# A change to a kernel

A Trainium2 kernel in Tile for eight cores. Each change is traced through the code before it is run; then its result is given, and at the end why.

## The inputs

From the reference program:

~~~python
D_MODEL = 2048
BATCH = 1
SEQ = 256
DEPTH = 1
CHUNK = 64
HEAD_DIM = 64
D_SSD = D_MODEL
D_RWKV = D_MODEL
D_MIX = D_SSD + D_RWKV
SSD_HEADS = D_SSD // HEAD_DIM
SSD_GROUPS = 4
SSD_HPG = SSD_HEADS // SSD_GROUPS
SSD_STATE = 128
CONV_WIDTH = 4
D_XBC = D_SSD + 2 * SSD_GROUPS * SSD_STATE
RWKV_HEADS = D_RWKV // HEAD_DIM
DECAY_LORA = 96
AAA_LORA = 96
GATE_LORA = 256
D_RWKV_IN = 3 * D_RWKV + DECAY_LORA + AAA_LORA + GATE_LORA
D_IN = D_SSD + D_XBC + SSD_HEADS + D_RWKV_IN
D_FF = -(-8 * D_MODEL // (3 * 256)) * 256
RMS_EPS = 1e-6
GATED_NORM_EPS = 1e-5
GN_EPS = 64e-5
kernel_name = "hymba_style_ssd_rwkv7_hybrid_block"
_first_inputs = setup_float32
_narrow_inputs = setup_float32
~~~

The reference program's inputs, by name, type and shape, before any split over the cores:

~~~text
x: bfloat16 [1, 256, 2048]
norm1_g: bfloat16 [1, 2048]
w_in: bfloat16 [1, 2048, 11744]
ssd_conv_w: bfloat16 [1, 4, 3072]
ssd_conv_b: bfloat16 [1, 3072]
ssd_dt_bias: bfloat16 [1, 32]
ssd_A_log: bfloat16 [1, 32]
ssd_D: bfloat16 [1, 32]
ssd_norm_g: bfloat16 [1, 2048]
rwkv_mu: bfloat16 [1, 6592]
rwkv_w0: bfloat16 [1, 2048]
rwkv_w2: bfloat16 [1, 96, 2048]
rwkv_a0: bfloat16 [1, 2048]
rwkv_a2: bfloat16 [1, 96, 2048]
rwkv_g2: bfloat16 [1, 256, 2048]
rwkv_k_k: bfloat16 [1, 2048]
rwkv_k_a: bfloat16 [1, 2048]
rwkv_r_k: bfloat16 [1, 2048]
rwkv_gn_w: bfloat16 [1, 2048]
rwkv_gn_b: bfloat16 [1, 2048]
w_out: bfloat16 [1, 4096, 2048]
norm2_g: bfloat16 [1, 2048]
w_gate: bfloat16 [1, 2048, 5632]
w_up: bfloat16 [1, 2048, 5632]
w_down: bfloat16 [1, 5632, 2048]
norm_f_g: bfloat16 [2048]
~~~

## The kernel

This version passes the check below. Parts that the changes do not touch are left out, as marked.

~~~python
import numpy as np
import ml_dtypes
import concourse.bass as bass
import concourse.tile as tile
from concourse import mybir
F32 = mybir.dt.float32
BF = mybir.dt.bfloat16
AF = mybir.ActivationFunctionType
OP = mybir.AluOpType
AX = mybir.AxisListType
GROUPS = [list(range(8))]
ALL8 = ("core_a", "core_b", "hbm")
D = 2048
O_Z, O_XS, O_B, O_C, O_DT = 0, 2048, 4096, 4608, 5120
O_R = 5152
O_K, O_V, O_L = O_R + 2048, O_R + 4096, O_R + 6144
DC = 0.6065306597126334
PR_G1, PR_MU, PR_MUL = 0, 8, 11
PR_W0, PR_A0, PR_KK, PR_KA, PR_RK, PR_CBX, PR_CWX, PR_CBB, PR_CWB = 0, 1, 2, 3, 4, 5, 6, 10, 11
def input_shard_spec():
    s8 = (None, ALL8)
    return {
        "ssd_dt_bias": s8, "ssd_A_log": s8, "ssd_D": s8, "ssd_norm_g": s8,
        "rwkv_w0": s8, "rwkv_a0": s8, "rwkv_k_k": s8, "rwkv_k_a": s8, "rwkv_r_k": s8,
        "rwkv_gn_w": s8, "rwkv_gn_b": s8,
        "rwkv_w2": (None, None, ALL8), "rwkv_a2": (None, None, ALL8), "rwkv_g2": (None, None, ALL8),
        "w_gate": (None, None, ALL8), "w_up": (None, None, ALL8), "w_down": (None, ALL8, None),
    }
def _consts():
    i = np.arange(128)
    cols, off = [], {}
    def add(name, a):
        off[name] = (sum(c.shape[1] for c in cols), a.shape[1])
        cols.append(a.astype(np.float32))
# ... lines 35 to 50 left out
    return np.concatenate(cols, axis=1).astype(ml_dtypes.bfloat16), off
def kernel(tc, ins, outs):
    nc = tc.nc
    out = outs[0]
    V, S, G, T, SP = nc.vector, nc.scalar, nc.gpsimd, nc.tensor, nc.sync
# ... lines 56 to 65 left out
    with ExitStack() as es:
# ... lines 67 to 71 left out
        wp = mix_pool.__enter__()
        pA = es.enter_context(tc.psum_pool(name="pA", bufs=4))
        pB = es.enter_context(tc.psum_pool(name="pB", bufs=4))
        def psA(name, shape=(128, 512), dt=F32):
            return pA.tile(list(shape), dt, name=name, tag="a")
        def psB(name, shape=(128, 512), dt=F32):
            return pB.tile(list(shape), dt, name=name, tag="b")
        def st(name, shape, dt=BF):
            return wp.tile(list(shape), dt, name=name)
        def st0(name, shape, dt=BF):
            return p0.tile(list(shape), dt, name=name)
        def stt(tag, name, shape, dt=BF, bufs=2):
            return wp.tile(list(shape), dt, name=name, tag=tag, bufs=bufs)
        def wtile(name, shape, off, dt=BF):
            return wt.tile(list(shape), dt, name=name, offset=off)
        O_WL, O_X, O_XT = 49152, 49152 + 2304, 49152 + 2304 + 8192
        O_LOR, O_CS = O_XT + 8192, O_XT + 12288
        def after(a, b):
            tc.add_manual_dep(a.ins, b.ins.name, mybir.DependencyInfo(mybir.DependencyClass.Sync, mybir.DependencyReason.DATA), reason="pace")
        x = ins["x"]
        x_sb = wtile("x_sb", [128, 2, D], O_X)
        xT = wtile("xT", [128, 16, 256], O_XT)
        SP.dma_start(out=x_sb[:, 0, :], in_=x[0, 0:128, :])
        SP.dma_start(out=x_sb[:, 1, :], in_=x[0, 128:256, :])
        warm = st("warm", [128, 1], F32)
        V.memset(warm[:], 0.0)
        S.activation(warm[:], warm[:], AF.Exp)
        prow, prow2, prow3 = st("prow", [32, 256]), st("prow2", [32, 256]), st("prow3", [32, 256])
        for t in (prow, prow2, prow3):
            V.memset(t[:], 0.0)
        small = st("small", [128, 4])
        V.memset(small[:], 0.0)
        cst = st0("cst", [128, cnp.shape[1]])
        S.dma_start(out=cst[:, 0:130], in_=c_dram[:, 0:130])
        S.dma_start(out=prow[PR_G1:PR_G1 + 8, :], in_=ins["norm1_g"][0, :].rearrange("(r c) -> r c", c=256))
        def C(name):
            o, n = coff[name]
            return cst[:, o:o + n]
        ident = C("ident")
# ... lines 111 to 116 left out
        wL = wtile("wL", [128, 16, 68], O_WL)
        SP.dma_start(out=wL[:, :, 0:64], in_=w_in[:, :, bass.ds(pid * (-64) + (O_L + 384), 64)])
        SP.dma_start(out=wL[:, :, 64:68], in_=w_in[:, :, bass.ds(pid * 4 + O_DT, 4)])
        wreg = {}
        def wload(name, base):
            t = wtile(name, [128, 16, 256], len(wreg) * 8192)
            wreg[name] = t
            ds = []
            for q in range(2):
                ds.append(SP.dma_start(out=t[:, q * 8:(q + 1) * 8, :], in_=w_in[:, q * 8:(q + 1) * 8, bass.ds(pid * 256 + base, 256)]))
            return t, ds
        wK, _ = wload("wK", O_K)
        wR, _ = wload("wR", O_R)
        G.dma_start(out=small[64:68, 0:1], in_=ins["ssd_dt_bias"][0, :].unsqueeze(1))
        G.dma_start(out=small[64:68, 1:2], in_=ins["ssd_A_log"][0, :].unsqueeze(1))
        for r, n in ((PR_W0, "rwkv_w0"), (PR_A0, "rwkv_a0"), (PR_KK, "rwkv_k_k"), (PR_KA, "rwkv_k_a"), (PR_RK, "rwkv_r_k")):
            G.dma_start(out=prow2[r:r + 1, :], in_=ins[n][:, :])
# ... lines 134 to 136 left out
        V.memset(g2p[64:128], 0.0)
        w2, a2_, g2 = ins["rwkv_w2"], ins["rwkv_a2"], ins["rwkv_g2"]
        SP.dma_start(out=w2p[0:32, 0, :], in_=w2[0, 64:96, :])
        SP.dma_start(out=w2p[0:64, 1, :], in_=w2[0, 0:64, :])
        SP.dma_start(out=a2p[0:64, 0, :], in_=a2_[0, 32:96, :])
        SP.dma_start(out=a2p[32:64, 1, :], in_=a2_[0, 0:32, :])
        SP.dma_start(out=prow3[PR_CBX:PR_CBX + 1, :], in_=cb[0:1, bass.ds(pid * 256, 256)])
        SP.dma_start(out=prow3[PR_CWX:PR_CWX + 4, :], in_=cw[0, :, bass.ds(pid * 256, 256)])
        for j, o in ((0, 2048), (1, 2560)):
            SP.dma_start(out=prow3[PR_CBB:PR_CBB + 1, j * 128:(j + 1) * 128], in_=cb[0:1, bass.ds(grp * 128 + o, 128)])
            SP.dma_start(out=prow3[PR_CWB:PR_CWB + 4, j * 128:(j + 1) * 128], in_=cw[0, :, bass.ds(grp * 128 + o, 128)])
        wV, vd = wload("wV", O_V)
        nh = st0("nh", [128, 8], F32)
        V.memset(nh[:], -0.5)
        def rsqrt(dst, src, scale, eps, n):
            V.tensor_scalar(dst, src, scale, eps, op0=OP.mult, op1=OP.add)
            return G.tensor_tensor(dst, dst, nh[:, 0:n], op=OP.pow)
        junk = st0("junk", [128, 256])
        ss = st("ss", [128, 2, 2], F32)
        rs = st("rs", [128, 2], F32)
        sc = st("sc", [128, 1], F32)
        u = x_sb
        xj = xT[:].rearrange("p a b -> p (a b)")
        HD = D // 2
        S.activation(xj[:, 0:HD], x_sb[:, 0, 0:HD], AF.Square, accum_out=ss[:, 0, 0:1])
        V.tensor_tensor_reduce(out=xj[:, HD:D], in0=x_sb[:, 0, HD:], in1=x_sb[:, 0, HD:], scale=1.0, scalar=0.0,
                               op0=OP.mult, op1=OP.add, accum_out=ss[:, 0, 1:2])
        S.activation(xj[:, D:2 * D], x_sb[:, 1, :], AF.Square, accum_out=ss[:, 1, 0:1])
        V.tensor_tensor(sc[:], ss[:, 0, 0:1], ss[:, 0, 1:2], op=OP.add)
        pow0 = rsqrt(rs[:, 0:1], sc[:], 1.0 / D, 1e-6, 1)
        def gset(dst, val):
            after(G.memset(dst, val), pow0)
        pcp = psB("pcp", [128, 2, 32], BF)
        for i in range(2):
            T.transpose(pcp[:, i, :], prow[:, i * 128:(i + 1) * 128], ident[0:32, 0:32])
        pca = st("pca", [128, 2, 32], F32)
        V.tensor_copy(pca[:], pcp[:])
        pda = st("pda", [128, 2, 4], F32)
        V.tensor_scalar(pda[:], pca[:, :, PR_MU:PR_MU + 4], -1.0, 1.0, op0=OP.mult, op1=OP.add)
        for tt in range(2):
# ... lines 177 to 185 left out
            for hf in range(2):
                tp = tps[hf]
                for q in range(2):
# ... lines 189 to 192 left out
                    if na < 4:
                        b0 = q + 2 * na
                        V.tensor_tensor(
                            xT[:, hf * 8 + b0:hf * 8 + 8:2, tt * 128:(tt + 1) * 128], tp[:, b0:8:2, :],
                            pca[:, q, r0 + na:r0 + 4].unsqueeze(2).to_broadcast([128, 4 - na, 128]), op=OP.mult)
        def proj(ps, w, c0, m=128, ks=range(16)):
            for k in ks:
                T.matmul(ps[0:m, :], w[:, k, c0:c0 + m], xT[:, k, :], start=(k == 0), stop=(k == 15))
        def shift_gen(name, w, row, r, pss=None):
            a = stt("sha", name + "_a", [128, 2, 256])
            b = stt("shb", name + "_b", [128, 2, 257])
            V.memset(b[:, :, 0:1], 0.0)
            for i in range(2):
                if pss:
                    ps = pss[i]
                else:
                    ps = psA(name + "ps", [128, 256])
                    proj(ps, w, i * 128, ks=range(8))
                    yield
                    proj(ps, w, i * 128, ks=range(8, 16))
                S.activation(a[:, i, :], ps[:], AF.Copy, scale=pda[:, i, row:row + 1])
                V.tensor_scalar(b[:, i, 1:257], ps[:], pca[:, i, PR_MU + row:PR_MU + row + 1], None, op0=OP.mult)
                V.tensor_tensor(r[:, i, :], a[:, i, :], b[:, i, 0:256], op=OP.add)
                yield
        psL = psA("psL", [128, 256])
        psK = [psA("k0ps", [128, 256]) for _ in range(2)]
        for tt in range(2):
            cols = slice(tt * 128, tt * 128 + 128)
            for ps, w, c0, m in ((psL, wL, 0, 68), (psK[0], wK, 0, 128), (psK[1], wK, 128, 128)):
                for k in range(16):
                    T.matmul(ps[0:m, cols], w[:, k, c0:c0 + m], xT[:, k, cols], start=(k == 0), stop=(k == 15))
        lb = st("lb", [64, 257])
        V.memset(lb[:, 0:1], 0.0)
        V.tensor_scalar(lb[:, 1:257], psL[0:64, :], pca[0:64, 0, PR_MUL:PR_MUL + 1], None, op0=OP.mult)
        lo = st("lo", [64, 256])
        lo_done = V.scalar_tensor_tensor(lo[:], psL[0:64, :], pda[0:64, 0, 3:4], lb[:, 0:256], op0=OP.mult, op1=OP.add)
        lor = wtile("lor", [64, 8, 256], O_LOR)
        with tc.collective(replica_groups=GROUPS, shared_outs=[lor[:]], sems=1, stream="lora") as cc:
            (sem,) = cc.sems
            inc = cc.remote_dma_broadcast_einops(lor[:], lo[:], remote_sem=sem, repeat="R p f -> S p R f")
            cc.wait_inc(sem, inc, acquire=[lor[:]])
        dtt = st("dtt", [128, 256], F32)
        gset(dtt[:], 0.0)
        dsm = st("dsm", [128, 2], F32)
        after(V.tensor_copy(dsm[64:68, :], small[64:68, 0:2]), lo_done)
        S.activation(dsm[64:68, 1:2], dsm[64:68, 1:2], AF.Exp)
        S.activation(dtt[64:68, :], psL[64:68, :], AF.Softplus, bias=dsm[64:68, 0:1])
        S.activation(warm[64:68], dtt[64:68, 0:1], AF.Exp)
        kk0 = st("k0", [128, 2, 256])
        for _ in shift_gen("k0", wK, 1, kk0, psK):
            pass
        after(vd[1], lo_done)
        eo = coff["E0"][0]
        cd = SP.dma_start(out=cst[:, 130:eo], in_=c_dram[:, 130:eo])
        after(cd, lo_done)
        pc = st("pc", [128, 2, 32], F32)
        pd = st("pd", [128, 2, 9], F32)
        hcb = st("hcb", [128, 2, 2], F32)
        def P(i, r):
            return pc[:, i, r:r + 1]
        pcp = psB("pcp2", [128, 2, 32], BF)
        for i in range(2):
            tr = T.transpose(pcp[:, i, :], prow2[:, i * 128:(i + 1) * 128], ident[0:32, 0:32])
            if i == 0:
                after(tr, lo_done)
        V.tensor_copy(pc[:, :, 0:5], pcp[:, :, 0:5])
        V.tensor_scalar(pd[:, :, 4:6], pc[:, :, PR_W0:PR_W0 + 2], 0.5, None, op0=OP.mult)
        V.tensor_scalar(pd[:, :, 6:7], pc[:, :, PR_KA:PR_KA + 1], 0.5, None, op0=OP.mult)
        V.tensor_scalar(pd[:, :, 7:8], pc[:, :, PR_KA:PR_KA + 1], -0.5, 1.0, op0=OP.mult, op1=OP.add)
        kkr, ksq, kp = st("kkr", [128, 2, 256]), st("ksq", [128, 2, 256]), st("kp", [128, 2, 256])
        for i in range(2):
# ... lines 264 to 266 left out
        for tt in range(2):
# ... lines 268 to 277 left out
        late = []
        def ld(dst, src, paced=None):
            d = SP.dma_start(out=dst, in_=src)
            late.append(d)
            after(d, lo_done)
            return d
        wBC = wtile("wBC", [128, 16, 256], len(wreg) * 8192)
# ... lines 285 to 288 left out
        wX, _ = wload("wX", O_XS)
        c32 = st0("c32", [128, 384], F32)
        ld(c32[:], f_dram[:, :])
        def rowb(name, src):
            t = st(name, [128, 256])
            ld(t[:], src.partition_broadcast(128))
            return t
# ... lines 296 to 298 left out
        sng = rowb("sng", ins["ssd_norm_g"][0, :])
# ... lines 300 to 312 left out
        big = list(zd)
        def ldb(dst, src):
            d = SP.dma_start(out=dst, in_=src)
            after(d, big[-2])
            big.append(d)
        wO = st0("wO", [128, 4, D])
        for j in range(4):
            o = (0, 128, 2048, 2176)[j]
            ldb(wO[:, j, :], ins["w_out"][0][bass.ds(pid * 256 + o, 128), :])
        wg = ins["w_gate"][0].rearrange("(k p) c -> p k c", p=128)
        wu = ins["w_up"][0].rearrange("(k p) c -> p k c", p=128)
        wD = [st0("wD%d" % j, [128, D]) for j in range(4)]
        wGU = []
        def load_ffn():
            for q in range(2):
                for j, w in enumerate((wg, wu)):
                    t = wtile("wF%d%d" % (q, j), [128, 8, 704], (q * 2 + j) * 11264)
                    wGU.append(t)
                    for s in range(2):
                        ldb(t[:, s * 4:s * 4 + 4, :], w[:, q * 8 + s * 4:q * 8 + s * 4 + 4, :])
            wD.extend(wtile("wD%d" % j, [128, D], O_XT + (j - 4) * 4096) for j in (4, 5))
            G.memset(wD[5][64:128, :], 0.0)
            for j in range(6):
                n = 128 if j < 5 else 64
                ldb(wD[j][0:n, :], ins["w_down"][0][j * 128:j * 128 + n, :])
        rr, vv = st("r0", [128, 2, 256]), st("v0", [128, 2, 256])
        gR, gV = shift_gen("r0", wR, 0, rr), shift_gen("v0", wV, 2, vv)
        next(gR)
        next(gR)
        thw = wtile("thw", [128, 2, 256], O_CS, F32)
        tha = st("tha", [128, 2, 256])
        pw, pa = psB("pw", [128, 2, 256]), psB("pa", [128, 2, 256])
        cs = wtile("cs", [128, 2, 2, 128], O_CS + 2048, F32)
        rst = st("rst", [128, 4, 128])
        gset(rst[:], 1.0)
        G.memset(rst[:, :, 0:1], 0.0)
# ... lines 349 to 357 left out
        def halves(t, i):
            return t[:, i, :].rearrange("p (b c) -> p b c", b=2)
        for i in range(2):
            for j in range(2):
                T.matmul(pw[:, i, :], w2p[:, j, i * 128:(i + 1) * 128], tw[:, j, :], start=(j == 0), stop=(j == 1))
            S.activation(thw[:, i, :], pw[:, i, :], AF.Tanh, scale=0.5, bias=pd[:, i, 4:5])
            V.tensor_scalar(thw[:, i, :], thw[:, i, :], 0.5, 0.5, op0=OP.mult, op1=OP.add)
            V.tensor_tensor_scan(cs[:, i].rearrange("p b c -> p (b c)"), rst[:, 0:2, :].rearrange("p a b -> p (a b)"),
# ... lines 366 to 381 left out
        def c4(t):
            return t[:].rearrange("p a (b c) -> p a b c", b=2)
        rk = st("rk", [128, 2, 256])
        def prep():
            for i in range(2):
                V.tensor_scalar(kp[:, i, :], tha[:, i, :], pd[:, i, 6:7], pd[:, i, 7:8], op0=OP.mult, op1=OP.add)
            V.tensor_tensor(kp[:], kp[:], kk0[:], op=OP.mult)
            V.tensor_tensor(c4(kh), c4(kp), Wi[:], op=OP.mult)
            for e in range(2):
                sl = slice(e * 64, e * 64 + 64)
                V.tensor_tensor(arz[sl, e::2, :, 1, :], c4(rr)[sl], Wc[sl, :, :, 2:130], op=OP.mult)
            G.tensor_tensor(ar[:, :, 1, 0, :], c4(kkr)[:, :, 1], Wc[:, :, 1, 1:129], op=OP.mult)
            G.tensor_tensor(ar[:, :, 1, 1, :], c4(rr)[:, :, 1], Wc[:, :, 1, 2:130], op=OP.mult)
            S.activation(sg[0:64], lor[:, 0:4, :], AF.Tanh, scale=0.5)
        def bc4(name):
            return C(name).unsqueeze(1).to_broadcast([128, 4, 128])
        def ev(eng, dst, src):
            if eng is S:
                S.activation(dst, src, AF.Copy)
            else:
                V.tensor_copy(dst, src)
        Ak, Rk, Rb, P2, P2T, Mo2 = {}, {}, {}, {}, {}, {}
        def score(name, c, src, ar_):
            ps = psB(name, [128, 4, 128])
            for h in range(4):
                T.matmul(ps[:, h, :], src[:, h // 2, c * 128:c * 128 + 128], arz[:, h, c, ar_, :], start=True, stop=True)
            return ps
        def mm4(name, l, r):
            ps = psB(name, [128, 4, 128])
            for h in range(4):
                T.matmul(ps[:, h, :], l[:, h, :], r[:, h, :], start=True, stop=True)
            return ps
        def sb4(name):
            return stt("ch", name, [128, 4, 128], bufs=15)
        def chain(c):
# ... lines 417 to 434 left out
            V.tensor_tensor(Q1[:], M1[:], bc4("ident"), op=OP.add)
# ... lines 436 to 463 left out
            V.tensor_tensor(N8[:], b[:], bc4("ident"), op=OP.add)
# ... lines 465 to 467 left out
            PT = sb4("PT0_%d" % c)
# ... lines 469 to 474 left out
            for lv in range(2):
                z = mm4("z1", Mo[lv], PT)
                ZT = sb4("ZT%d_%d" % (lv, c))
                S.activation(ZT[:], z[:], AF.Copy)
                yield
                if lv == 0:
# ... lines 481 to 483 left out
                    PT = PTn
# ... lines 485 to 496 left out
        def tokmajor(name, src, tt, scale=None):
            tp = psA(name + "p", [128, 4, 64], BF)
            for i in range(2):
                T.transpose(tp[:, 2 * i:2 * i + 2, :], src[:, i, tt * 128:(tt + 1) * 128], ident)
            d = st(name, [128, 4, 64])
            if scale is None:
                S.activation(d[:], tp[:], AF.Copy)
            else:
                V.tensor_tensor(d[:], tp[:], scale.unsqueeze(2).to_broadcast([128, 4, 64]), op=OP.mult)
            return d
        vt, kt, bt, A1, A2 = {}, {}, {}, {}, {}
        bon = st("bon", [128, 2, 4], F32)
        def rwkv_side():
# ... lines 510 to 513 left out
            for i in range(2):
                V.scalar_tensor_tensor(rk[:, i, :], rr[:, i, :], P(i, PR_RK), kp[:, i, :], op0=OP.mult, op1=OP.mult)
            pbn = psA("pbn", [128, 2, 4])
            for tt in range(2):
                for i in range(2):
# ... lines 519 to 523 left out
            for tt in range(2):
                pg = psA("pg", [128, 256])
                for j in range(4):
                    T.matmul(pg[:], sg[:, 3 - j, tt * 128:(tt + 1) * 128], g2p[:, j, :], start=(j == 0), stop=(j == 3))
                g_sb = st("g_sb%d" % tt, [128, 256])
                S.activation(g_sb[:], pg[:], AF.Copy)
                a1, a2 = st("a1_%d" % tt, [128, 256]), st("a2_%d" % tt, [128, 4, 64])
                G.tensor_tensor(a1[:], g_sb[:], gnw[:], op=OP.mult)
                G.tensor_tensor(a2[:], vt[tt][:], bon[:, tt, :].unsqueeze(2).to_broadcast([128, 4, 64]), op=OP.mult)
                a2f = a2[:].rearrange("p a b -> p (a b)")
                G.tensor_tensor(a2f, a2f, gnb[:], op=OP.add)
                G.tensor_tensor(a2f, a2f, g_sb[:], op=OP.mult)
                A1[tt], A2[tt] = a1, a2
                yield
        yT = st0("yT", [128, 4, 256])
        yz = st("yz", [128, 2, 256])
        srs = st("srs", [128, 2], F32)
        def ssd_params():
            pcp = psA("pcp3", [128, 2, 32], BF)
            for i in range(2):
                T.transpose(pcp[:, i, :], prow3[:, i * 128:(i + 1) * 128], ident[0:32, 0:32])
            V.tensor_copy(pc[:, :, 5:32], pcp[:, :, 5:32])
            V.tensor_scalar(hcb[:, :, 0:1], pc[:, :, PR_CBX:PR_CBX + 1], 0.5, None, op0=OP.mult)
            V.tensor_scalar(hcb[:, :, 1:2], pc[:, :, PR_CBB:PR_CBB + 1], 0.5, None, op0=OP.mult)
        def convsilu(name, w, i, cwr, hc, res):
            ps = psA(name + "ps", [128, 256])
            proj(ps, w, i * 128, ks=range(8))
            yield
            proj(ps, w, i * 128, ks=range(8, 16))
            e = stt("cve", name + "_e", [128, 260])
            V.memset(e[:, 0:4], 0.0)
            S.activation(e[:, 4:260], ps[:], AF.Copy)
            dgs = []
            for j in range(4):
                dg = stt("cvd", name + "_d%d" % j, [128, 128], bufs=6)
                G.tensor_scalar(dg[:], ident, P(i, cwr + j), None, op0=OP.mult)
                dgs.append(dg)
            yield
            pcv = psA(name + "cv", [128, 256])
            for j in range(4):
                T.matmul(pcv[:], dgs[j][:], e[:, 1 + j:257 + j], start=(j == 0), stop=(j == 3))
            th, hx = stt("cvt", name + "_t", [128, 256]), stt("cvh", name + "_h", [128, 256])
            S.activation(th[:], pcv[:], AF.Tanh, scale=0.5, bias=hcb[:, i, hc:hc + 1])
            S.activation(hx[:], pcv[:], AF.Identity, scale=0.5, bias=hcb[:, i, hc:hc + 1])
            o = st(name, [128, 256])
            V.scalar_tensor_tensor(o[:], th[:], 1.0, hx[:], op0=OP.add, op1=OP.mult)
            res.append(o)
        def ssd():
            ssd_params()
            BCc, xs = [], []
            yield from convsilu("Bc", wBC, 0, PR_CWB, 1, BCc)
            yield from convsilu("Cc", wBC, 1, PR_CWB, 1, BCc)
            Bc, Cc = BCc
            adt, one = st("adt", [128, 256], F32), st("one", [128, 256])
            gset(one[:], 1.0)
            V.tensor_scalar(adt[64:68, :], dtt[64:68, :], dsm[64:68, 1:2], -1.0, op0=OP.mult, op1=OP.mult)
            V.tensor_tensor_scan(adt[64:68, :], one[64:68, :], adt[64:68, :], 0.0, op0=OP.mult, op1=OP.add)
            V.tensor_copy(dtt[96:100, :], adt[64:68, :])
            dta = st("dta", [128, 256])
            gset(dta[:], 0.0)
            V.tensor_copy(dta[64:68, :], adt[64:68, :])
            V.tensor_tensor(adt[64:68, :], adt[64:68, :], dta[64:68, :], op=OP.subtract)
            V.tensor_copy(dta[96:100, :], dta[64:68, :])
            V.tensor_copy(dta[64:68, :], adt[64:68, :])
            V.tensor_tensor(dta[32:36, :], adt[64:68, :], dta[64:68, :], op=OP.subtract)
            yield from convsilu("xs0", wX, 0, PR_CWX, 0, xs)
            yield from convsilu("xs1", wX, 1, PR_CWX, 0, xs)
            CB = []
            for tt in range(2):
                n = 256 - tt * 128
                ps = psA("cbp", [128, n])
                T.matmul(ps[:], Bc[:, tt * 128:(tt + 1) * 128], Cc[:, tt * 128:256], start=True, stop=True)
                cbt = st("cb%d" % tt, [128, n])
                S.activation(cbt[:], ps[:], AF.Copy)
                CB.append(cbt)
            dcl = st("dcl", [128, 2, 2, 4], F32)
            for tt in range(2):
                tp = psA("dtp", [128, 128])
                T.transpose(tp[:], dtt[:, tt * 128:(tt + 1) * 128], c32[:, 0:128])
                V.tensor_copy(dcl[:, tt, 0, :], tp[:, 64:68])
                V.tensor_scalar(dcl[:, tt, 1, :], tp[:, 96:100], -1.0, None, op0=OP.mult)
# ... lines 605 to 607 left out
            for tt in range(2):
                ps = psA("zps", [128, 256])
                for k in range(8):
                    T.matmul(ps[:], xT[:, k, tt * 128:(tt + 1) * 128], wZ[:, k, :], start=(k == 0), stop=False)
                yield
                for k in range(8, 16):
                    T.matmul(ps[:], xT[:, k, tt * 128:(tt + 1) * 128], wZ[:, k, :], start=False, stop=(k == 15))
                th, hz = stt("cvt", "zt%d" % tt, [128, 256]), stt("cvh", "zh%d" % tt, [128, 256])
                S.activation(th[:], ps[:], AF.Tanh, scale=0.5)
# ... lines 617 to 628 left out
            for tt in range(2):
                n = 256 - tt * 128
                m = st("ssm%d" % tt, [128, 4, n])
                for h in range(4):
                    ps = psA("lps", [128, n])
                    T.matmul(ps[:], C("sel%d" % h), dta[:, tt * 128:256], start=True, stop=False)
                    T.matmul(ps[:, 0:128], ident, C("neg"), start=False, stop=True)
                    S.activation(m[:, h, :], ps[:], AF.Exp, bias=dcl[:, tt, 1, h:h + 1])
                    if h == 1:
                        yield
                V.tensor_tensor(m[:], m[:], CB[tt][:].unsqueeze(1).to_broadcast([128, 4, n]), op=OP.mult)
                Ms.append(m)
                yield
            sq = st("sq", [128, 2], F32)
            for lt in range(2):
                ps = psA("yps", [128, 4, 64])
                for h in range(4):
                    for tt in range(lt + 1):
                        o = (lt - tt) * 128
                        T.matmul(ps[:, h, :], Ms[tt][:, h, o:o + 128], Xd[tt][:, h, :], start=(tt == 0), stop=(tt == lt))
                psf = ps[:].rearrange("p a b -> p (a b)")
                V.tensor_tensor(yz[:, lt, :], psf, Xu[lt][:].rearrange("p a b -> p (a b)"), op=OP.add)
                V.tensor_tensor(yz[:, lt, :], yz[:, lt, :], zz[:, lt, :], op=OP.mult)
                S.activation(junk[:, 0:256], yz[:, lt, :], AF.Square, accum_out=sq[:, lt:lt + 1])
            yield
            sqr = st("sqr", [128, 8, 2], F32)
            with tc.collective(replica_groups=GROUPS, shared_outs=[sqr[:]], sems=1, stream="sq") as cc:
                (sem,) = cc.sems
                inc = cc.remote_dma_broadcast_einops(sqr[:], sq[:], remote_sem=sem, repeat="R p f -> S p R f")
                cc.wait_inc(sem, inc, acquire=[sqr[:]])
            sqm = st("sqm", [128, 2, 8], F32)
            V.tensor_tensor(sqm[:], sqr[:].rearrange("p r t -> p t r"), pmask[:].unsqueeze(1).to_broadcast([128, 2, 8]), op=OP.mult)
            V.tensor_reduce(srs[:], sqm[:], axis=AX.X, op=OP.add)
            rsqrt(srs[:], srs[:], 1.0, 1e-5, 2)
        def to_yT(k0, src, tt):
            tp = psB("ytp", [128, 2, 128], BF)
            for i in range(2):
                T.transpose(tp[:, i, :], src[:, i * 128:(i + 1) * 128], ident)
            S.activation(yT[:, k0:k0 + 2, tt * 128:(tt + 1) * 128], tp[:], AF.Copy)
        def ssd_out(tt):
            V.scalar_tensor_tensor(yz[:, tt, :], yz[:, tt, :], srs[:, tt:tt + 1], sng[:], op0=OP.mult, op1=OP.mult)
            to_yT(0, yz[:, tt, :], tt)
        Sb = st("Sb", [128, 2, 128])
        def mm4n(ps, l, r, start=True, stop=True):
            for h in range(4):
                T.matmul(ps[:, h, :], l[:, h, :], r[:, h, :], start=start, stop=stop)
        def chunk_out(c):
            ps = psB("rhs", [128, 4, 64])
            for i in range(2):
                if c:
                    T.matmul(ps[:, 2 * i:2 * i + 2, :], ar[:, i, c, 0, :], Sb[:, i, :], start=True, stop=False)
                for h in (2 * i, 2 * i + 1):
                    T.matmul(ps[:, h, :], Ak[c][:, h, :], vt[c][:, h, :], start=(c == 0), stop=(c == 0 or h == 2 * i + 1))
            rh = st("rh%d" % c, [128, 4, 64])
            S.activation(rh[:], ps[:], AF.Copy)
            yield
            w = st("w%d" % c, [128, 4, 64])
            ps = psB("wps", [128, 4, 64])
            mm4n(ps, P2[c], rh)
            V.tensor_copy(w[:], ps[:])
            yield
            x_ = st("x%d" % c, [128, 4, 64])
            ps = psB("xps", [128, 4, 64])
            mm4n(ps, Mo2[c], w)
            V.tensor_copy(x_[:], ps[:])
            yield
            ps = psB("ups", [128, 4, 64])
            mm4n(ps, P2[c], x_)
            us = st("us%d" % c, [128, 4, 64])
            V.tensor_tensor(us[:], ps[:], w[:], op=OP.add)
            yield
            py = psB("py", [128, 4, 64])
            for i in range(2):
                if c:
                    T.matmul(py[:, 2 * i:2 * i + 2, :], ar[:, i, c, 1, :], Sb[:, i, :], start=True, stop=False)
                for h in (2 * i, 2 * i + 1):
                    T.matmul(py[:, h, :], Rk[c][:, h, :], vt[c][:, h, :], start=(c == 0), stop=False)
                    T.matmul(py[:, h, :], Rb[c][:, h, :], us[:, h, :], start=False, stop=(c == 0 or h == 2 * i + 1))
            mean = st("mean%d" % c, [128, 4], F32)
            var = st("var%d" % c, [128, 4], F32)
            yc = st("yc%d" % c, [128, 4, 64])
            y2 = st("y2%d" % c, [128, 4, 64])
            V.tensor_reduce(mean[:], py[:], axis=AX.X, op=OP.add)
            V.scalar_tensor_tensor(yc[:], mean[:].unsqueeze(2).to_broadcast([128, 4, 64]), -1.0 / 64, py[:], op0=OP.mult, op1=OP.add)
            yield
            V.tensor_tensor(y2[:], yc[:], yc[:], op=OP.mult)
            V.tensor_reduce(var[:], y2[:], axis=AX.X, op=OP.add)
            yield
            rsqrt(var[:], var[:], 1.0 / 64, 64e-5, 4)
            V.tensor_tensor(yc[:], yc[:], A1[c][:].rearrange("p (a b) -> p a b", a=4), op=OP.mult)
            yield
            if c == 0:
                pS = psB("pS", [128, 2, 128])
                for i in range(2):
                    hs = slice(2 * i, 2 * i + 2)
                    T.matmul(pS[:, i, :], kt[0][:, hs, :], vt[0][:, hs, :], start=True, stop=False)
                    T.matmul(pS[:, i, :], bt[0][:, hs, :], us[:, hs, :], start=False, stop=True)
                for i in range(2):
                    V.scalar_tensor_tensor(Sb[:, i, :], pS[:, i, :], dcol[:, i:i + 1], C("bd64"), op0=OP.mult, op1=OP.mult)
            yo = st("yo%d" % c, [128, 256])
            for h in range(4):
                V.scalar_tensor_tensor(yo[:, h * 64:(h + 1) * 64], yc[:, h, :], var[:, h:h + 1], A2[c][:, h, :], op0=OP.mult, op1=OP.add)
            yield
            to_yT(2, yo[:], c)
        def run(*gens):
            for _ in gens[0]:
                for g in gens[1:]:
                    next(g, None)
        def drain(*gens):
            gens = list(gens)
            while gens:
                for g in list(gens):
                    if next(g, gens) is gens:
                        gens.remove(g)
        hres = st0("hres", [128, 2, 256], F32)
        def evac(dst, src, j):
            if j % 2:
                S.activation(dst, src, AF.Copy)
            else:
                V.tensor_copy(dst, src)
        def scatter_sum(tag, piece, part, rec, res):
            for q in range(2):
                for j in (2 * q, 2 * q + 1):
                    ps = piece(j)
                    o = j * 512
                    if j == 3:
                        V.tensor_copy(part[:, o:o + 256], ps[:, 0:256])
                        S.activation(part[:, o + 256:o + 512], ps[:, 256:512], AF.Copy)
                    else:
                        evac(part[:, o:o + 512], ps, j)
                    yield
                cols = slice(q * 1024, q * 1024 + 1024)
                with tc.collective(replica_groups=GROUPS, shared_outs=[rec[q][:]], sems=1, stream="rs%s%d" % (tag, q)) as cc:
                    (sem,) = cc.sems
                    inc = cc.remote_dma_broadcast_einops(rec[q][:], part[:, cols], remote_sem=sem, rearrange="R (S a) f -> S (R a) f")
                    cc.wait_inc(sem, inc, acquire=[rec[q][:]])
            yield
            ps = psB("rps", [128, 256])
            for cg in range(8):
                if cg == 4:
                    yield
                T.matmul(ps[:], C("E%d" % cg), rec[cg // 4][:, (cg % 4) * 256:(cg % 4 + 1) * 256], start=(cg == 0), stop=(cg == 7))
            res.append(ps)
        def norm(tag, h, gain, v):
            q = st0("q" + tag, [128, 1], F32)
            S.activation(junk[:, 0:256], h, AF.Square, accum_out=q[:])
            yield
            ps = psB("nps", [128, 1])
            T.matmul(ps[:], c32[:, 128:256], q[:], start=True, stop=True)
            r = st0("r" + tag, [128, 1], F32)
            rsqrt(r[:], ps[:], 1.0, 1e-6, 1)
            V.scalar_tensor_tensor(v[:], h, r[:], gain, op0=OP.mult, op1=OP.mult)
            yield
        def outproj(a):
            def piece(j):
                ps = psA("ops", [128, 512])
                for k in range(4):
                    T.matmul(ps[:], yT[:, k, a * 128:(a + 1) * 128], wO[:, k, j * 512:(j + 1) * 512], start=(k == 0), stop=(k == 3))
                return ps[:]
            return piece
        vT, rBs = {}, {}
        def ex(a, part, rec, ev_):
            res = []
            yield from scatter_sum("o%d" % a, outproj(a), part, rec, res)
            V.tensor_tensor(hres[:, a, :], res[0][:], xo[:, a, :], op=OP.add)
            v = st("v%d" % a, [128, 256])
            V.tensor_tensor(v[:], hres[:, a, :], n2, op=OP.mult)
            q, r = st0("qn%d" % a, [128, 1], F32), st0("rn%d" % a, [128, 1], F32)
            S.activation(junk[:, 0:256], hres[:, a, :], AF.Square, accum_out=q[:])
            yield
            tp = psB("vtp", [128, 2, 128], BF)
            for j in range(2):
                T.transpose(tp[:, j, :], v[:, j * 128:(j + 1) * 128], ident)
            mine = st("vm%d" % a, [128, 8, 2, 16])
            V.tensor_copy(mine[:], tp[:].rearrange("p j (i c) -> p c j i", c=8))
            with tc.collective(replica_groups=GROUPS, shared_outs=[ev_[:]], sems=1, stream="ag%d" % a) as cc:
                (sem,) = cc.sems
                inc = cc.remote_dma_broadcast_einops(ev_[:], mine[:].rearrange("p c j i -> p (c j i)"), remote_sem=sem, repeat="R p f -> S p R f")
                ps = psB("nps", [128, 1])
                T.matmul(ps[:], c32[:, 128:256], q[:], start=True, stop=True)
                rsqrt(r[:], ps[:], 1.0, 1e-6, 1)
                rd, rrow = st0("rd%d" % a, [128, 16], F32), st0("rrow%d" % a, [128, 16], F32)
                V.tensor_scalar(rd[:], C("mask16"), r[:], None, op0=OP.mult)
                ps = psB("rbp", [128, 16])
                T.matmul(ps[:], c32[:, 256:384], rd[:], start=True, stop=True)
                V.tensor_copy(rrow[:], ps[:])
                cc.wait_inc(sem, inc, acquire=[ev_[:]])
            yield
            rB = st0("rB%d" % a, [128, 8, 16], F32)
            with tc.collective(replica_groups=GROUPS, shared_outs=[rB[:]], sems=1, stream="rb%d" % a) as cc:
                (sem,) = cc.sems
                inc = cc.remote_dma_broadcast_einops(rB[:], rrow[:], remote_sem=sem, repeat="R p f -> S p R f")
                cc.wait_inc(sem, inc, acquire=[rB[:]])
            rBs[a] = rB[:].rearrange("p r i -> p (r i)")
            vT[a] = ev_
            yield
        def ffn(a, act):
            e = vT[a][:].rearrange("p r (k i) -> p r k i", i=16)
            V.memset(act[64:128, 5, :], 0.0)
            def gu(ps, which, j):
                for k in range(16):
                    T.matmul(ps[:], wGU[(k // 8) * 2 + which][:, k % 8, j * 128:(j + 1) * 128], e[:, :, k, :], start=(k == 0), stop=(k == 15))
            rB = rBs[a]
            for j in range(5):
                pg = psA("fg", [128, 128])
                gu(pg, 0, j)
                yield
                pu = psA("fu", [128, 128])
                gu(pu, 1, j)
                gr, gs = stt("gr", "gr%d_%d" % (a, j), [128, 128], F32), stt("gs", "gs%d_%d" % (a, j), [128, 128], F32)
                V.tensor_tensor(gr[:], pg[:], rB, op=OP.mult)
                S.activation(gs[:], gr[:], AF.Silu)
                ur = stt("ur", "ur%d_%d" % (a, j), [128, 128], F32)
                V.tensor_tensor(ur[:], pu[:], rB, op=OP.mult)
                V.tensor_tensor(act[:, j, :], gs[:], ur[:], op=OP.mult)
                yield
            pg = psA("fg", [128, 128])
            for k in range(16):
                T.matmul(pg[:], wE[:, k, :], e[:, :, k, :], start=(k == 0), stop=(k == 15))
            gr, gs, us_ = st("gr%d_5" % a, [128, 128], F32), st("gs%d_5" % a, [64, 128], F32), st("fus%d" % a, [64, 128], F32)
            V.tensor_tensor(gr[:], pg[:], rB, op=OP.mult)
            S.activation(gs[:], gr[0:64, :], AF.Silu)
            V.tensor_copy(us_[:], gr[64:128, :])
            V.tensor_tensor(act[0:64, 5, :], gs[:], us_[:], op=OP.mult)
            yield
        def down(a, act, part, rec):
            def piece(j):
                ps = psA("dps", [128, 512])
                for k in range(6):
                    T.matmul(ps[:], act[:, k, :], wD[k][:, j * 512:(j + 1) * 512], start=(k == 0), stop=(k == 5))
                return ps[:]
            res = []
            yield from scatter_sum("d%d" % a, piece, part, rec, res)
            hf = st("hf%d" % a, [128, 256], F32)
            V.tensor_tensor(hf[:], res[0][:], hres[:, a, :], op=OP.add)
            y = st("y%d" % a, [128, 256])
            yield from norm("f%d" % a, hf[:], nf, y)
            fin = st("fin%d" % a, [128, 8, 256])
            o = out[0, a * 128:(a + 1) * 128, :].rearrange("(r i) (cg c) -> (i cg) r c", i=16, cg=8)
            for q in range(2):
                rows = slice(q * 64, q * 64 + 64)
                with tc.collective(replica_groups=GROUPS, shared_outs=[fin[rows]], sems=1, stream="fin%d%d" % (a, q)) as cc:
                    (sem,) = cc.sems
                    inc = cc.remote_dma_broadcast_einops(fin[rows], y[rows], remote_sem=sem, repeat="R p f -> S p R f")
                    cc.wait_inc(sem, inc, acquire=[fin[rows]])
            yield
            SP.dma_start(out=o[0:64], in_=fin[0:64])
            S.dma_start(out=o[64:128], in_=fin[64:128])
        f, side, c0, c1 = ssd(), rwkv_side(), chain(0), chain(1)
        next(gV)
        next(gV)
        next(c0)
        prep()
        next(gV)
        next(gV, None)
        next(f)
        next(c1)
        next(f)
        next(c0)
        next(side)
        next(f)
        for n, _ in enumerate(c0):
            next(f, None)
            next(side, None)
            if n % 2:
                next(c1)
        drain(side)
        o0 = chunk_out(0)
        for _ in o0:
            if next(f, c1) is c1:
                next(c1, None)
        drain(f)
        pn2 = psA("pn2", [128, 512])
        T.matmul(pn2[:], C("cgsel"), nrow[:], start=True, stop=True)
        S.activation(n2f[:], pn2[:], AF.Copy)
        ssd_out(0)
        ssd_out(1)
        def second():
            yield from c1
            yield from chunk_out(1)
        part0 = wtile("part0", [128, D], 45056)
        rec0 = [wtile("rec0_%d" % q, [128, 1024], O_LOR + q * 2048) for q in range(2)]
        ev0 = wtile("ev0", [128, 8, 256], O_CS)
        sec = second()
        for _ in ex(0, part0, rec0, ev0):
            next(sec, None)
        drain(sec)
        mix_pool.__exit__(None, None, None)
        wp = es.enter_context(tc.sbuf_pool(name="late", bufs=1, reuse_waits="tile"))
        wE = st("wE", [128, 16, 128])
        for q in range(2):
            for j in range(2):
                V.tensor_copy(wE[:, q * 8:q * 8 + 8, j * 64:j * 64 + 64], wGU[q * 2 + j][:, :, 640:704])
        def bufs(tag):
            return st("part" + tag, [128, D]), [st("rec%s_%d" % (tag, q), [128, 1024]) for q in range(2)]
        ev1 = st("ev1", [128, 8, 256])
        e1 = ex(1, *bufs("o1"), ev1)
        for _ in range(4):
            next(e1)
        act0, act1 = st("act0", [128, 6, 128]), st("act1", [128, 6, 128])
        for _ in ffn(0, act0):
            next(e1, None)
        drain(e1)
        d0 = down(0, act0, *bufs("d0"))
        for _ in range(4):
            next(d0)
        for _ in ffn(1, act1):
            next(d0, None)
        drain(d0)
        drain(down(1, act1, *bufs("d1")))
~~~

## The check

Each version is built for the chip and then run in the instruction-level simulator with its race detector on. The run must end, and the outputs must be finite and agree with the reference within bounds. A version can fail by a data race, a semaphore race, a deadlock, NaN or inf, wrong values, a read of memory that it has not written, or a refusal by the build. The simulator fills memory that was never written with NaN and refuses most reads of bytes that still belong to an earlier tile. Tile gives a tile its slot at its first write; tiles of one tag take their slots in the order in which the code first writes them, while other ready work may be reordered; a deadlock over slots is found when the kernel is built. The race detector takes semaphore waits and drains, with what follows from them, as order. Queue order serves between TensorE's matmuls and transposes, except in the row-tile case below; on another engine it does not order a compute instruction's write after an earlier compute instruction's read, whatever the distance. It also counts as data races, when nothing orders them, two engines on one PSUM bank and 32-partition quadrant, reads included; two matmuls from different row tiles of one tiling mode into one bank and quadrant; and two Pool instructions in which different Q7 cores both read or both write the same 16 partitions, the cores being counted from each operand's start partition. A wait on an engine's compute instruction covers its earlier compute instructions. Most reads of SBUF or PSUM bytes last written under another tensor's name are refused, padding included.

## Change 1, to the kernel above

~~~diff
--- before.py
+++ after.py
@@ -140,12 +140,12 @@
         SP.dma_start(out=w2p[0:64, 1, :], in_=w2[0, 0:64, :])
         SP.dma_start(out=a2p[0:64, 0, :], in_=a2_[0, 32:96, :])
         SP.dma_start(out=a2p[32:64, 1, :], in_=a2_[0, 0:32, :])
+        wV, vd = wload("wV", O_V)
         SP.dma_start(out=prow3[PR_CBX:PR_CBX + 1, :], in_=cb[0:1, bass.ds(pid * 256, 256)])
         SP.dma_start(out=prow3[PR_CWX:PR_CWX + 4, :], in_=cw[0, :, bass.ds(pid * 256, 256)])
         for j, o in ((0, 2048), (1, 2560)):
             SP.dma_start(out=prow3[PR_CBB:PR_CBB + 1, j * 128:(j + 1) * 128], in_=cb[0:1, bass.ds(grp * 128 + o, 128)])
             SP.dma_start(out=prow3[PR_CWB:PR_CWB + 4, j * 128:(j + 1) * 128], in_=cw[0, :, bass.ds(grp * 128 + o, 128)])
-        wV, vd = wload("wV", O_V)
         nh = st0("nh", [128, 8], F32)
         V.memset(nh[:], -0.5)
         def rsqrt(dst, src, scale, eps, n):
@@ -216,11 +216,12 @@
                 yield
         psL = psA("psL", [128, 256])
         psK = [psA("k0ps", [128, 256]) for _ in range(2)]
-        for tt in range(2):
+        lk = ((psL, wL, 0, 68), (psK[0], wK, 0, 128), (psK[1], wK, 128, 128))
+        for tt, b in ((0, 0), (0, 1), (1, 0), (0, 2), (1, 1), (1, 2)):
+            ps, w, c0, m = lk[b]
             cols = slice(tt * 128, tt * 128 + 128)
-            for ps, w, c0, m in ((psL, wL, 0, 68), (psK[0], wK, 0, 128), (psK[1], wK, 128, 128)):
-                for k in range(16):
-                    T.matmul(ps[0:m, cols], w[:, k, c0:c0 + m], xT[:, k, cols], start=(k == 0), stop=(k == 15))
+            for k in range(16):
+                T.matmul(ps[0:m, cols], w[:, k, c0:c0 + m], xT[:, k, cols], start=(k == 0), stop=(k == 15))
         lb = st("lb", [64, 257])
         V.memset(lb[:, 0:1], 0.0)
         V.tensor_scalar(lb[:, 1:257], psL[0:64, :], pca[0:64, 0, PR_MUL:PR_MUL + 1], None, op0=OP.mult)
@@ -233,11 +234,7 @@
             cc.wait_inc(sem, inc, acquire=[lor[:]])
         dtt = st("dtt", [128, 256], F32)
         gset(dtt[:], 0.0)
-        dsm = st("dsm", [128, 2], F32)
-        after(V.tensor_copy(dsm[64:68, :], small[64:68, 0:2]), lo_done)
-        S.activation(dsm[64:68, 1:2], dsm[64:68, 1:2], AF.Exp)
-        S.activation(dtt[64:68, :], psL[64:68, :], AF.Softplus, bias=dsm[64:68, 0:1])
-        S.activation(warm[64:68], dtt[64:68, 0:1], AF.Exp)
+        V.tensor_copy(dtt[64:68, :], psL[64:68, :])
         kk0 = st("k0", [128, 2, 256])
         for _ in shift_gen("k0", wK, 1, kk0, psK):
             pass
@@ -339,6 +336,12 @@
         gR, gV = shift_gen("r0", wR, 0, rr), shift_gen("v0", wV, 2, vv)
         next(gR)
         next(gR)
+        pcp = psB("pcp3", [128, 2, 32], BF)
+        for i in range(2):
+            tr = T.transpose(pcp[:, i, :], prow3[:, i * 128:(i + 1) * 128], ident[0:32, 0:32])
+        V.tensor_copy(pc[:, :, 5:32], pcp[:, :, 5:32])
+        V.tensor_scalar(hcb[:, :, 0:1], pc[:, :, PR_CBX:PR_CBX + 1], 0.5, None, op0=OP.mult)
+        V.tensor_scalar(hcb[:, :, 1:2], pc[:, :, PR_CBB:PR_CBB + 1], 0.5, None, op0=OP.mult)
         thw = wtile("thw", [128, 2, 256], O_CS, F32)
         tha = st("tha", [128, 2, 256])
         pw, pa = psB("pw", [128, 2, 256]), psB("pa", [128, 2, 256])
@@ -535,17 +538,11 @@
                 G.tensor_tensor(a2f, a2f, g_sb[:], op=OP.mult)
                 A1[tt], A2[tt] = a1, a2
                 yield
+        dsm = st("dsm", [128, 2], F32)
         yT = st0("yT", [128, 4, 256])
         yz = st("yz", [128, 2, 256])
         srs = st("srs", [128, 2], F32)
-        def ssd_params():
-            pcp = psA("pcp3", [128, 2, 32], BF)
-            for i in range(2):
-                T.transpose(pcp[:, i, :], prow3[:, i * 128:(i + 1) * 128], ident[0:32, 0:32])
-            V.tensor_copy(pc[:, :, 5:32], pcp[:, :, 5:32])
-            V.tensor_scalar(hcb[:, :, 0:1], pc[:, :, PR_CBX:PR_CBX + 1], 0.5, None, op0=OP.mult)
-            V.tensor_scalar(hcb[:, :, 1:2], pc[:, :, PR_CBB:PR_CBB + 1], 0.5, None, op0=OP.mult)
-        def convsilu(name, w, i, cwr, hc, res):
+        def conv_proj(name, w, i, cwr, box):
             ps = psA(name + "ps", [128, 256])
             proj(ps, w, i * 128, ks=range(8))
             yield
@@ -558,7 +555,10 @@
                 dg = stt("cvd", name + "_d%d" % j, [128, 128], bufs=6)
                 G.tensor_scalar(dg[:], ident, P(i, cwr + j), None, op0=OP.mult)
                 dgs.append(dg)
-            yield
+            box.append((name, i, e, dgs))
+            yield
+        def conv_silu(box, hc):
+            name, i, e, dgs = box.pop(0)
             pcv = psA(name + "cv", [128, 256])
             for j in range(4):
                 T.matmul(pcv[:], dgs[j][:], e[:, 1 + j:257 + j], start=(j == 0), stop=(j == 3))
@@ -567,27 +567,33 @@
             S.activation(hx[:], pcv[:], AF.Identity, scale=0.5, bias=hcb[:, i, hc:hc + 1])
             o = st(name, [128, 256])
             V.scalar_tensor_tensor(o[:], th[:], 1.0, hx[:], op0=OP.add, op1=OP.mult)
-            res.append(o)
+            return o
+        def softplus():
+            V.tensor_copy(dsm[64:68, :], small[64:68, 0:2])
+            S.activation(dsm[64:68, 1:2], dsm[64:68, 1:2], AF.Exp)
+            S.activation(dtt[64:68, :], dtt[64:68, :], AF.Softplus, bias=dsm[64:68, 0:1])
+            S.activation(warm[64:68], dtt[64:68, 0:1], AF.Exp)
         def ssd():
-            ssd_params()
-            BCc, xs = [], []
-            yield from convsilu("Bc", wBC, 0, PR_CWB, 1, BCc)
-            yield from convsilu("Cc", wBC, 1, PR_CWB, 1, BCc)
-            Bc, Cc = BCc
+            box = []
+            yield from conv_proj("Bc", wBC, 0, PR_CWB, box)
+            yield from conv_proj("Cc", wBC, 1, PR_CWB, box)
+            Bc = conv_silu(box, 1)
+            yield from conv_proj("xs0", wX, 0, PR_CWX, box)
+            Cc = conv_silu(box, 1)
             adt, one = st("adt", [128, 256], F32), st("one", [128, 256])
             gset(one[:], 1.0)
-            V.tensor_scalar(adt[64:68, :], dtt[64:68, :], dsm[64:68, 1:2], -1.0, op0=OP.mult, op1=OP.mult)
+            G.tensor_scalar(adt[64:68, :], dtt[64:68, :], dsm[64:68, 1:2], -1.0, op0=OP.mult, op1=OP.mult)
             V.tensor_tensor_scan(adt[64:68, :], one[64:68, :], adt[64:68, :], 0.0, op0=OP.mult, op1=OP.add)
-            V.tensor_copy(dtt[96:100, :], adt[64:68, :])
+            G.tensor_copy(dtt[96:100, :], adt[64:68, :])
             dta = st("dta", [128, 256])
             gset(dta[:], 0.0)
-            V.tensor_copy(dta[64:68, :], adt[64:68, :])
-            V.tensor_tensor(adt[64:68, :], adt[64:68, :], dta[64:68, :], op=OP.subtract)
-            V.tensor_copy(dta[96:100, :], dta[64:68, :])
-            V.tensor_copy(dta[64:68, :], adt[64:68, :])
-            V.tensor_tensor(dta[32:36, :], adt[64:68, :], dta[64:68, :], op=OP.subtract)
-            yield from convsilu("xs0", wX, 0, PR_CWX, 0, xs)
-            yield from convsilu("xs1", wX, 1, PR_CWX, 0, xs)
+            G.tensor_copy(dta[64:68, :], adt[64:68, :])
+            G.tensor_tensor(adt[64:68, :], adt[64:68, :], dta[64:68, :], op=OP.subtract)
+            G.tensor_copy(dta[96:100, :], dta[64:68, :])
+            G.tensor_copy(dta[64:68, :], adt[64:68, :])
+            G.tensor_tensor(dta[32:36, :], adt[64:68, :], dta[64:68, :], op=OP.subtract)
+            yield from conv_proj("xs1", wX, 1, PR_CWX, box)
+            xs = [conv_silu(box, 0), conv_silu(box, 0)]
             CB = []
             for tt in range(2):
                 n = 256 - tt * 128
@@ -651,6 +657,8 @@
                 V.tensor_tensor(yz[:, lt, :], yz[:, lt, :], zz[:, lt, :], op=OP.mult)
                 S.activation(junk[:, 0:256], yz[:, lt, :], AF.Square, accum_out=sq[:, lt:lt + 1])
             yield
+            ssd_out(0)
+            ssd_out(1)
             sqr = st("sqr", [128, 8, 2], F32)
             with tc.collective(replica_groups=GROUPS, shared_outs=[sqr[:]], sems=1, stream="sq") as cc:
                 (sem,) = cc.sems
@@ -666,7 +674,7 @@
                 T.transpose(tp[:, i, :], src[:, i * 128:(i + 1) * 128], ident)
             S.activation(yT[:, k0:k0 + 2, tt * 128:(tt + 1) * 128], tp[:], AF.Copy)
         def ssd_out(tt):
-            V.scalar_tensor_tensor(yz[:, tt, :], yz[:, tt, :], srs[:, tt:tt + 1], sng[:], op0=OP.mult, op1=OP.mult)
+            V.tensor_tensor(yz[:, tt, :], yz[:, tt, :], sng[:], op=OP.mult)
             to_yT(0, yz[:, tt, :], tt)
         Sb = st("Sb", [128, 2, 128])
         def mm4n(ps, l, r, start=True, stop=True):
@@ -749,13 +757,7 @@
         def scatter_sum(tag, piece, part, rec, res):
             for q in range(2):
                 for j in (2 * q, 2 * q + 1):
-                    ps = piece(j)
-                    o = j * 512
-                    if j == 3:
-                        V.tensor_copy(part[:, o:o + 256], ps[:, 0:256])
-                        S.activation(part[:, o + 256:o + 512], ps[:, 256:512], AF.Copy)
-                    else:
-                        evac(part[:, o:o + 512], ps, j)
+                    piece(j, part[:, j * 512:(j + 1) * 512])
                     yield
                 cols = slice(q * 1024, q * 1024 + 1024)
                 with tc.collective(replica_groups=GROUPS, shared_outs=[rec[q][:]], sems=1, stream="rs%s%d" % (tag, q)) as cc:
@@ -780,11 +782,15 @@
             V.scalar_tensor_tensor(v[:], h, r[:], gain, op0=OP.mult, op1=OP.mult)
             yield
         def outproj(a):
-            def piece(j):
-                ps = psA("ops", [128, 512])
-                for k in range(4):
-                    T.matmul(ps[:], yT[:, k, a * 128:(a + 1) * 128], wO[:, k, j * 512:(j + 1) * 512], start=(k == 0), stop=(k == 3))
-                return ps[:]
+            def piece(j, dst):
+                pss = []
+                for k0 in (0, 2):
+                    ps = psA("ops", [128, 512])
+                    for k in (k0, k0 + 1):
+                        T.matmul(ps[:], yT[:, k, a * 128:(a + 1) * 128], wO[:, k, j * 512:(j + 1) * 512], start=(k == k0), stop=(k == k0 + 1))
+                    pss.append(ps)
+                V.tensor_copy(dst, pss[1][:])
+                V.scalar_tensor_tensor(dst, pss[0][:], srs[:, a:a + 1], dst, op0=OP.mult, op1=OP.add)
             return piece
         vT, rBs = {}, {}
         def ex(a, part, rec, ev_):
@@ -852,11 +858,15 @@
             V.tensor_tensor(act[0:64, 5, :], gs[:], us_[:], op=OP.mult)
             yield
         def down(a, act, part, rec):
-            def piece(j):
+            def piece(j, dst):
                 ps = psA("dps", [128, 512])
                 for k in range(6):
                     T.matmul(ps[:], act[:, k, :], wD[k][:, j * 512:(j + 1) * 512], start=(k == 0), stop=(k == 5))
-                return ps[:]
+                if j == 3:
+                    V.tensor_copy(dst[:, 0:256], ps[:, 0:256])
+                    S.activation(dst[:, 256:512], ps[:, 256:512], AF.Copy)
+                else:
+                    evac(dst, ps[:], j)
             res = []
             yield from scatter_sum("d%d" % a, piece, part, rec, res)
             hf = st("hf%d" % a, [128, 256], F32)
@@ -879,6 +889,7 @@
         next(gV)
         next(c0)
         prep()
+        softplus()
         next(gV)
         next(gV, None)
         next(f)
@@ -901,8 +912,6 @@
         pn2 = psA("pn2", [128, 512])
         T.matmul(pn2[:], C("cgsel"), nrow[:], start=True, stop=True)
         S.activation(n2f[:], pn2[:], AF.Copy)
-        ssd_out(0)
-        ssd_out(1)
         def second():
             yield from c1
             yield from chunk_out(1)
@@ -915,18 +924,21 @@
         drain(sec)
         mix_pool.__exit__(None, None, None)
         wp = es.enter_context(tc.sbuf_pool(name="late", bufs=1, reuse_waits="tile"))
+        def bufs(tag):
+            return st("part" + tag, [128, D]), [st("rec%s_%d" % (tag, q), [128, 1024]) for q in range(2)]
+        ev1 = st("ev1", [128, 8, 256])
+        act0, act1 = st("act0", [128, 6, 128]), st("act1", [128, 6, 128])
         wE = st("wE", [128, 16, 128])
         for q in range(2):
             for j in range(2):
-                V.tensor_copy(wE[:, q * 8:q * 8 + 8, j * 64:j * 64 + 64], wGU[q * 2 + j][:, :, 640:704])
-        def bufs(tag):
-            return st("part" + tag, [128, D]), [st("rec%s_%d" % (tag, q), [128, 1024]) for q in range(2)]
-        ev1 = st("ev1", [128, 8, 256])
+                G.tensor_copy(wE[:, q * 8:q * 8 + 8, j * 64:j * 64 + 64], wGU[q * 2 + j][:, :, 640:704])
         e1 = ex(1, *bufs("o1"), ev1)
+        f0 = ffn(0, act0)
+        for _ in range(2):
+            next(f0)
         for _ in range(4):
             next(e1)
-        act0, act1 = st("act0", [128, 6, 128]), st("act1", [128, 6, 128])
-        for _ in ffn(0, act0):
+        for _ in f0:
             next(e1, None)
         drain(e1)
         d0 = down(0, act0, *bufs("d0"))
~~~

### Trace

1. Hunks in order.
   - The `wV` load moves above the `prow3` loads, with the same `wreg` index.
   - The `psL`/`psK` matmuls are reordered into six (tt, b) pairs.
   - `dtt[64:68]` becomes a raw copy of `psL`; Exp and Softplus move to `softplus()`.
   - The `prow3` transposes move earlier, from tag "a" to tag "b".
   - `convsilu` splits into `conv_proj` and `conv_silu` with a `box`.
   - The `adt`/`dta` operations on partitions 64:68, 96:100 and 32:36 move from V to G, except the `tensor_tensor_scan`, which stays on V.
   - `ssd_out` runs inside `ssd` without `srs`; `outproj` applies `srs` instead.
   - `scatter_sum` hands a destination to `piece`.
   - The late pool is reordered, the `wE` copies go to G, and `f0` takes two steps before `e1`.

2. `wload` uses `len(wreg) * 8192`. Order is wK 0, wR 8192, wV 16384 both before and after, and `wBC` still sees 3 entries. `vd[1]` still exists for `after(vd[1], lo_done)`. Closed.

3. Reordered matmuls: the pairs are (0,0),(0,1),(1,0),(0,2),(1,1),(1,2). Each of three tiles gets both halves, 16 matmuls each, start at k=0. Groups in one bank are finished one before the next opens, on disjoint columns. A start clears bits only, not data, as the Trainium skill's page on PSUM states, so the finished half survives. Closed.

4. Is `dtt` right? The zero fill covers 128 partitions, then the raw copy fills 64:68. `softplus()` runs after `prep()` and before the first `next(f)`, so `dsm` and `dtt` are ready before `adt`. `small[64:68]` is loaded much earlier. The values match the old ones: Softplus of psL plus bias. Closed.

5. The `pcp3` transposes follow `next(gR)` twice. `pc` columns 5:32 and `hcb` are written before any `conv_proj`, whose diagonals read `P(i, cwr + j)`, and before `conv_silu`. The tag "b" tile is evacuated at once by V. Closed.

6. The `box` by hand: after Bc and Cc it holds two; the first pop is Bc. xs0 is appended, and the next pop is Cc. Then xs1, leaving xs0 and xs1, popped in order with hc 0. Tag "cve" has bufs=2: Bc and Cc occupy both, and `conv_silu` for Bc, which frees one, is coded before the e of xs0. "cvd" has bufs=6 while Bc and Cc make 8 diagonals before Bc's matmuls. Is that a deadlock? Cc's diagonals 2 and 3 wait for Bc's diagonals to be released by Bc's matmuls, which need only Bc's own four and e, and a psA slot. The slot frees without Cc's diagonals: `Ccps` is evacuated by S into e. With xs0, diagonals wait on Bc's and Cc's matmuls. Cc's matmuls come after xs0's diagonals in code but need only Cc's four. At xs0 the live set is Cc 4 plus 2 slots; xs0's diagonals 2 and 3 wait for Cc's matmuls, which do not need xs0. Other ready work may be reordered, so no cycle. Closed.

7. The Pool operations. Printed order on G around them:
   - four `G.tensor_scalar(dg[:], ident, ...)` for xs0, all 128 partitions;
   - `gset(one[:], 1.0)`, 128 partitions;
   - `G.tensor_scalar(adt[64:68, :], dtt[64:68, :], ...)`;
   - `G.tensor_copy(dtt[96:100, :], adt[64:68, :])`;
   - `gset(dta[:], 0.0)`, 128 partitions;
   - `G.tensor_copy(dta[64:68, :], adt[64:68, :])`.

   Cores count from each operand's start. In a 128-partition operation partitions 64-79 belong to core 4 and 96-111 to core 6. In an operand that starts at 64, 96 or 32 with four partitions, core 0 does the work.

8. Are these ordered? `gset(dta)` writes 64-79 with core 4, and the following copy writes the same bytes with core 0. The Trainium skill's GPSIMD page says consecutive Pool instructions are no barrier between cores: a core goes on as soon as its own share is done. A semaphore wait on the earlier Pool instruction or an explicit drain would order them. No printed line gives one; `after(..., pow0)` in `gset` points back at an early pow. Whether Tile emits a self-wait for this overlapping write is not printed.

9. The `adt` operation against its neighbours is weaker still. It takes `dtt` from Softplus on S and `dsm` from S, both issued earlier than the xs0 diagonals. It has no data dependence on `gset(one)` or on the diagonals. Core 4 reads `ident` and writes `dg` and `one` on 64-79, while core 0 reads `dtt` and writes `adt` on 64-79. The check counts different cores both reading or both writing the same 16 partitions. Nothing printed separates these. On V the old code had no such sharing, V being one pipeline. The suspicion stands.

10. `ssd_out` inside `ssd`: the Square reads `yz` before the in-place product by `sng`, and Tile orders that. `yT` 0:2 is unscaled; `outproj` gives pss[0] times `srs[:, a:a+1]` plus pss[1], with token rows on partitions. Same value. One PSUM input per V instruction. Two psA tiles per piece fit in four. Closed for values.

11. `srs` lifetime: `srs = st("srs", ...)` lies in the mix pool, yet `outproj(1)` runs under `e1`, after `mix_pool.__exit__`. Old code read it only before the exit. This is a read after release. The outcome depends on which late tile takes those bytes and how release treats a late accessor: a refused read, a slot deadlock, or luck. The layout is not printed, so this stays possible rather than certain.

12. `G.tensor_copy` into `wE` is SBUF to SBUF on 128 partitions. `f0` reads `vT[0]` and `rBs[0]`, both set by `ex(0)`. Closed. `down`'s evacuation is the old one moved.

13. Weighing: two faults stand. The Pool core sharing of steps 7 to 9 is met in `ssd`, well before the second output projection, and follows from the printed partition starts. The `srs` read after the pool's exit comes later in the run, unless the build turns it into a slot deadlock. The forecast is a data race on Pool between the 128-partition instructions and the four-partition ones.

Verdict before the run: it fails with a data race (chance of passing: 14 in 100).

### Result

The version deadlocked.

~~~text
concourse.bass_interp.DeadlockException: Deadlock detected!
Tile ops_1593 (needed by I-1594, InstMatmult from kernel.py::790) is waiting for a slot of tag 'a' of pool 'pA' (bufs=4); all of that tag's slots are held by fg_1544, fu_1561, ops_1585, ops_1588.
If the tiles on a line above must be live at the same time, raise bufs= for their tag or give some of them another tag.
Core 0, ins I-1528, BassTilePoolBoundary (release boundary of pool wp) from kernel.py::925 deadlocked waiting for instruction I-1613, InstTensorScalarPtr from kernel.py::793 to complete in instruction I-1528
Core 0, ins I-1528, BassTilePoolBoundary (release boundary of pool wp) from kernel.py::925 deadlocked waiting for instruction I-1592, InstTensorScalarPtr from kernel.py::793 to complete in instruction I-1528
Core 0, ins I-1528, BassTilePoolBoundary (release boundary of pool wp) from kernel.py::925 deadlocked waiting for instruction I-2340, BassTileRelease from test.py::544 to start in instruction I-1528
Core 0, ins I-1529, BassTilePoolBoundary (alloc boundary of pool late) from kernel.py::926 deadlocked waiting for instruction I-1528, BassTilePoolBoundary (release boundary of pool wp) from kernel.py::925 to start in instruction I-1529
Core 0, ins I-1536, InstTensorCopy from kernel.py::934 deadlocked waiting for instruction I-1529, BassTilePoolBoundary (alloc boundary of pool late) from kernel.py::926 to complete in instruction I-1536
Core 0, ins I-1537, InstTensorCopy from kernel.py::934 deadlocked waiting for instruction I-1529, BassTilePoolBoundary (alloc boundary of pool late) from kernel.py::926 to complete in instruction I-1537
Core 0, ins I-1538, 
~~~

## Trying a fix

Step 11 found it. I-1592 and I-1613 (line 793) read `srs` and write a late-pool part; release I-1528 waits for them, and they wait for allocation I-1529 behind it. Held `fg`, `fu` and `ops` slots follow. The message is cut. `srs` must outlive the mix pool.

~~~diff
--- before.py
+++ after.py
@@ -542,5 +542,5 @@
         yT = st0("yT", [128, 4, 256])
         yz = st("yz", [128, 2, 256])
-        srs = st("srs", [128, 2], F32)
+        srs = st0("srs", [128, 2], F32)
         def conv_proj(name, w, i, cwr, box):
             ps = psA(name + "ps", [128, 256])
~~~

With `srs` in the pool of `yT` and `hres`, no printed late reader touches a mix tile, so I-1528 no longer waits for work behind I-1529, and the psA slots drain. The pool grows by one small padded tile. The main risk is the Pool sharing of steps 7 to 9, which the build deadlock hid: four-partition operations starting at 64 beside full-width ones. That leaves the odds about even. Chance of passing: 50 in 100.

The patched version passed the check.

The pass confirms that moving `srs` cures the fault: the cycle at the pool's exit is gone, and the held psA slots needed no mending of their own. The patch adds no order and gives up no part of the change, only a few bytes held until the end. The Pool sharing the forecast feared did not fail the check; the patched version was not run on a chip, so that hazard stays unproven there.

## Why change 1 failed

The deciding rule comes from the message: the alloc boundary of the new pool, which lies on bytes of the old one, waits for the release boundary of the old one, which waits for every access to the old pool's tiles. An instruction that reads a tile of the old pool and writes one of the new therefore waits for itself.

Before the change `srs` was last read in `ssd_out`, before `mix_pool.__exit__`, and `outproj` did not touch it.

On a chip. The build stops while the instructions are being ordered, so no program exists and nothing reaches a chip.

The trace in hindsight. Step 11 reached the place but stopped: "The outcome depends on which late tile takes those bytes". No layout was needed. Nor is it "a read after release": the release waits for every access to the tile, so the late read holds the release back. The late reader of `srs` also writes `dst`, a tile of the new pool, and `bufs("o1")` and `piece(j, dst)` are printed.

Step 13 ranked this below a run-time race, though it allowed a slot deadlock, which the build meets before any run.

Step 10's "Two psA tiles per piece fit in four" holds: the second step of `f0` codes the reads that free its two tiles before `e1` opens one, and the patched version passed with both `ops` tiles still on tag "a".

Step 7's count of the cores stands; steps 8 and 9 do not hold as a forecast. The patched version keeps those Pool lines and passed. For step 8, Tile tracks the overlapping writes to `dta` and emits the wait. For step 9, what separates the pairs is not shown, and the pass settles nothing about the chip.

To carry over. When a change moves an access to a tile past its pool's exit, check whether that instruction, or one that it must wait for, uses a tile of the pool opened next: the new pool may wait for the old one's accessors, and the instruction then waits, directly or through others, for itself.
